# A change to a kernel

A Trainium2 kernel in Tile for eight cores. Each change is traced through the code before it is run; then its result is given, and at the end why.

## The inputs

From the reference program:

~~~python
D_MODEL = 1024
BATCH = 1
SEQ = 2048
DEPTH = 1
N_MIXERS = 3
EPS = 1e-6
CONV_WIDTH = 3
E_CONV = 2 * D_MODEL
HEAD_DIM = 64
ATT_HEADS = D_MODEL // HEAD_DIM
E_ATT = ATT_HEADS * HEAD_DIM
DILATION_PATTERNS = ((128, 1), (512, 4), (2048, 16))
N_DIL_GROUPS = len(DILATION_PATTERNS)
ATT_BLOCK = 128
REL_BUCKETS = 32
REL_MAX_DIST = 2048
NEG_INF = -1e30
E_SSM = D_MODEL
SSM_GROUP = 16
SSM_GROUPS = E_SSM // SSM_GROUP
SSM_STATE = 64
DT_MIN = 0.001
DT_MAX = 0.1
kernel_name = 'hybrid_conv_dilattn_s5_adaln_trunk'
_drawn_inputs = setup_float32
def setup_float32(seed: int = 0) -> dict:
    key = jax.random.key(0)
    ks = iter(jax.random.split(key, 64))
    def nrm(shape, scale):
        return jax.random.normal(next(ks), shape, jnp.float32) * scale
    D = D_MODEL
    inp = {}
    inp['x'] = nrm((BATCH, SEQ, D), 1.0)
    inp['c'] = nrm((BATCH, D), 1.0)
    inp['rel_bias'] = nrm((REL_BUCKETS, N_DIL_GROUPS * ATT_HEADS), 0.1)
    inp['final_g'] = 1.0 + nrm((D,), 0.01)
    def ada(prefix):
        inp[prefix + 'ada_w'] = nrm((D, 3 * D), 0.5 * D ** -0.5)
        inp[prefix + 'ada_b'] = nrm((3 * D,), 0.01)
    def conv_layer(prefix):
        ada(prefix)
        inp[prefix + 'w_in'] = nrm((D, 4 * E_CONV), D ** -0.5)
        inp[prefix + 'conv_w'] = nrm((CONV_WIDTH, E_CONV), CONV_WIDTH ** -0.5)
        inp[prefix + 'conv_b'] = nrm((E_CONV,), 0.01)
        inp[prefix + 'w_out'] = nrm((E_CONV, D), E_CONV ** -0.5)
    conv_layer('l0_')
    ada('l1_')
    inp['l1_w_in'] = nrm((D, (3 * N_DIL_GROUPS + 1) * E_ATT), D ** -0.5)
    inp['l1_w_out'] = nrm((E_ATT, D), E_ATT ** -0.5)
    ada('l2_')
    inp['l2_w_in'] = nrm((D, 2 * E_SSM), D ** -0.5)
    inp['l2_log_dt'] = jax.random.uniform(next(ks), (SSM_GROUPS,), jnp.float32, math.log(DT_MIN), math.log(DT_MAX))
    inp['l2_lambda_re'] = -0.5 + nrm((SSM_GROUPS, SSM_STATE), 0.01)
    inp['l2_lambda_im'] = math.pi * jnp.arange(SSM_STATE, dtype=jnp.float32)[None, :] + nrm((SSM_GROUPS, SSM_STATE), 0.01)
    inp['l2_b_re'] = nrm((SSM_GROUPS, SSM_STATE, SSM_GROUP), (2 * SSM_GROUP) ** -0.5)
    inp['l2_b_im'] = nrm((SSM_GROUPS, SSM_STATE, SSM_GROUP), (2 * SSM_GROUP) ** -0.5)
    inp['l2_c_re'] = nrm((SSM_GROUPS, SSM_GROUP, SSM_STATE), SSM_STATE ** -0.5)
    inp['l2_c_im'] = nrm((SSM_GROUPS, SSM_GROUP, SSM_STATE), SSM_STATE ** -0.5)
    inp['l2_d_skip'] = nrm((E_SSM,), 1.0)
    inp['l2_w_glu'] = nrm((E_SSM, E_SSM), E_SSM ** -0.5)
    inp['l2_b_glu'] = nrm((E_SSM,), 0.01)
    inp['l2_w_out'] = nrm((E_SSM, D), E_SSM ** -0.5)
    conv_layer('l3_')
    return inp
def setup_float32(seed=0):
    import zlib
    import numpy as np
    out = dict(_drawn_inputs(seed))
    spreads = {}
    factors = {'final_g': 35.599, 'l0_ada_b': 5.339, 'l0_conv_b': 26.422}
    for name, (base, spread) in spreads.items():
        noise = np.random.default_rng([zlib.crc32(name.encode()), seed]).standard_normal(out[name].shape)
        drawn = base * np.exp(spread * noise) if base else spread * noise
        out[name] = jnp.asarray(drawn.astype(out[name].dtype))
    for name, factor in factors.items():
        out[name] = (out[name] * factor).astype(out[name].dtype)
    return out
def setup_inputs():
    return {k: jnp.asarray(v).astype(jnp.bfloat16) for k, v in setup_float32(0).items()}
~~~

## The kernel

This version passes the check below.

~~~python
import numpy as np
import concourse.bass as bass
import concourse.tile as tile
from concourse import mybir
from concourse.libnrt import get_dma_mask_from_physical, logical_to_physical_core_id, PhysicalAddress
ACT = mybir.ActivationFunctionType
ALU = mybir.AluOpType
ENG = mybir.EngineType
BF = mybir.dt.bfloat16
F32 = mybir.dt.float32
GROUPS = [list(range(8))]
D, S, E = 1024, 2048, 2048
ROWS = S // 8
HALO = 2
NH = ROWS + HALO
KT = D // 128
ET = E // 128
EPS = 1e-6
CW = 256
NL = CW // 128
NARM = 512
EARLY_W = 2
SUBS = ((0, 64), (64, 64), (128, 32), (160, 32), (192, 32), (224, 32))
HC = 16
def input_shard_spec():
    return {"l0_ada_w": (None, ("core_a", "core_b", "hbm")), "l0_ada_b": (("core_a", "core_b", "hbm"),)}
def kernel(tc, ins, outs):
    nc = tc.nc
    x, c, fg = ins["x"], ins["c"], ins["final_g"]
    ada_w, ada_b = ins["l0_ada_w"], ins["l0_ada_b"]
    w_in, conv_w, conv_b, w_out = ins["l0_w_in"], ins["l0_conv_w"], ins["l0_conv_b"], ins["l0_w_out"]
    xf = x[0]
    outf = outs[0][0]
    mask_d = nc.inline_tensor(np.repeat((np.arange(8) > 0).astype(np.float32)[:, None], 128, axis=1), "mask_c")
    def after(inst, *deps):
        for d in deps:
            tc.add_manual_dep(inst.ins, d.ins.name, mybir.DependencyInfo(mybir.DependencyClass.Sync, mybir.DependencyReason.DATA), reason="queue order")
    with (
        tc.tile_pool(name="const", bufs=1) as cp,
        tc.tile_pool(name="wts", bufs=4) as wp,
        tc.tile_pool(name="work", bufs=2) as kp,
        tc.tile_pool(name="psum", bufs=8, space=bass.MemoryType.PSUM) as pp,
    ):
        def ps():
            return pp.tile([128, 512], F32, name="ps", tag="ps")
        zero = cp.tile([128, 512], BF, name="zero")
        ones = cp.tile([1, 128], BF, name="ones")
        dum = cp.tile([1, 2], F32, name="dum")
        eps_t = cp.tile([128, 1], F32, name="eps_t")
        ident = cp.tile([128, 128], BF, name="ident")
        b16 = cp.tile([16, 2, 8], F32, name="b16")
        c_sb = cp.tile([8, 128], BF, name="c_sb")
        ada_sb = cp.tile([128, KT, 384], BF, name="ada_sb")
        adb_sb = cp.tile([1, 384], BF, name="adb_sb")
        x_sb = cp.tile([128, 2, D], BF, name="x_sb")
        xh_sb = cp.tile([16, 128], BF, name="xh_sb")
        mask = cp.tile([128, 1], F32, name="mask")
        rows_sb = cp.tile([64, 128], BF, name="rows_sb")
        wo = cp.tile([128, ET, D], BF, name="wo")
        g_q = {64: cp.tile([128, 512], BF, name="g_q64"), 32: cp.tile([128, 256], BF, name="g_q32")}
        sc = cp.tile([128, 8], BF, name="sc")
        mine = cp.tile([1, 384], BF, name="mine")
        every = cp.tile([1, 8, 384], BF, name="every")
        ss = cp.tile([128, 2], F32, name="ss")
        sh = cp.tile([16, 1], F32, name="sh")
        sd = cp.tile([128, 2], F32, name="sd")
        shd = cp.tile([16, 1], F32, name="shd")
        rs = cp.tile([128, 2], F32, name="rs")
        rsh = cp.tile([16, 1], F32, name="rsh")
        junk = cp.tile([128, D], BF, name="junk")
        junk2 = cp.tile([128, D], BF, name="junk2")
        xn = cp.tile([128, 2, D], BF, name="xn")
        xhn = cp.tile([16, 128], BF, name="xhn")
        xhT = cp.tile([128, HALO, KT], F32, name="xhT")
        modc = cp.tile([128, 2, KT], F32, name="modc")
        hT = cp.tile([128, KT, HC + ROWS], BF, name="hT")
        t1 = cp.tile([128, HALO, KT], F32, name="t1")
        cv = cp.tile([128, 64], F32, name="cv")
        gate_bc = cp.tile([128, D], BF, name="gate_bc")
        yT = cp.tile([128, ET, ROWS], BF, name="yT")
        gats = [cp.tile([128, 8, D * r // 128], BF, name=f"gat{i}") for i, (_, r) in enumerate(SUBS)]
        mg = {r: cp.tile([128, 128], F32, name=f"mg{r}") for r in (64, 32)}
        with tc.manual_schedule(engines={ENG.PE, ENG.Activation, ENG.DVE, ENG.Pool, ENG.SP}):
            nc.vector.memset(zero[:], 0.0)
            nc.vector.memset(dum[:], 1.0)
            nc.vector.memset(ones[:], 1.0)
            nc.vector.memset(eps_t[:], EPS)
            nc.gpsimd.memset(ident[:], 1.0)
            nc.gpsimd.affine_select(out=ident[:], in_=ident[:], pattern=[[-1, 128]], compare_op=ALU.is_equal, fill=0.0, base=0, channel_multiplier=1)
            nc.gpsimd.memset(b16[:], 1.0)
            nc.gpsimd.affine_select(out=b16[:], in_=b16[:], pattern=[[-8, 2], [0, 8]], compare_op=ALU.is_ge, fill=0.0, base=0, channel_multiplier=1)
            nc.gpsimd.affine_select(out=b16[:], in_=b16[:], pattern=[[8, 2], [0, 8]], compare_op=ALU.is_ge, fill=0.0, base=7, channel_multiplier=-1)
            pid = nc.sync.partition_id()
            nc.scalar.dma_start(out=c_sb[:], in_=c[0].rearrange("(k p) -> k p", p=128))
            adv = ada_w.rearrange("(k p) n -> p k n", p=128)
            for h in range(2):
                nc.scalar.dma_start(out=ada_sb[:, 4 * h:4 * h + 4], in_=adv[:, 4 * h:4 * h + 4])
            nc.scalar.dma_start(out=adb_sb[:], in_=ada_b.rearrange("(o n) -> o n", o=1))
            hrow = nc.sync.snap((pid * ROWS + (S - HALO)) % S)
            nc.sync.dma_start(out=x_sb[:, 0, :], in_=xf[bass.ds(pid * ROWS, 128), :])
            nc.sync.dma_start(out=x_sb[:, 1, :], in_=xf[bass.ds(pid * ROWS + 128, 128), :])
            nc.sync.dma_start(out=xh_sb[:], in_=xf[bass.ds(hrow, HALO), :].rearrange("h (k p) -> (h k) p", p=128))
            nc.sync.dma_start(out=mask[:], in_=mask_d[bass.ds(pid, 1), :].rearrange("o p -> p o"))
            nc.scalar.activation(dum[:, 0:1], dum[:, 0:1], ACT.Silu)
            pw = ps()
            def spin(n):
                for _ in range(n):
                    nc.tensor.matmul(pw[:], lhsT=zero[:, 0:128], rhs=zero[:], start=True, stop=True)
            spin(3)
            wv = w_in.rearrange("(k p) (q e) -> p k q e", p=128, q=4)
            w_tiles = []
            late = []
            def load_chunk(j):
                wt = wp.tile([128, KT, 4, CW], BF, name="wt", tag="wt")
                sl = slice(j * CW, (j + 1) * CW)
                if j == 0:
                    for k in range(KT):
                        i = nc.sync.dma_start(out=wt[:, k], in_=wv[:, k, :, sl])
                        if k >= EARLY_W:
                            late.append(i)
                else:
                    for q in range(4):
                        nc.sync.dma_start(out=wt[:, :, q, :], in_=wv[:, :, q, sl])
                w_tiles.append(wt)
            load_chunk(0)
            nc.sync.dma_start(out=rows_sb[0:48, :], in_=conv_w.rearrange("t (e p) -> (t e) p", p=128))
            nc.sync.dma_start(out=rows_sb[48:64, :], in_=conv_b.rearrange("(e p) -> e p", p=128))
            load_chunk(1)
            load_chunk(2)
            load_chunk(3)
            for r in (64, 32):
                n = D * r // 128
                for q in range(128 // r):
                    nc.sync.dma_start(out=g_q[r][q * r:(q + 1) * r, :], in_=fg[q * n:(q + 1) * n].rearrange("(o n) -> o n", o=1).broadcast_to([r, n]))
            wov = w_out.rearrange("(e p) d -> p e d", p=128)
            def load_wo(h):
                nc.sync.dma_start(out=wo[:, 4 * h:4 * h + 4, :], in_=wov[:, 4 * h:4 * h + 4, :])
            for j in range(4, E // CW):
                if j in (5, 7):
                    load_wo((j - 5) // 2)
                load_chunk(j)
            load_wo(2)
            load_wo(3)
            pc = ps()
            pcb = pc[:].bitcast(BF)
            nc.tensor.transpose(pcb[:, 0:8], c_sb[:], ident[0:8, 0:8])
            nc.scalar.activation(sc[:], pcb[:, 0:8], ACT.Silu)
            nc.scalar.activation(dum[:, 1:2], dum[:, 0:1], ACT.Sqrt)
            spin(3)
            pm = ps()
            for k in range(KT):
                nc.tensor.matmul(pm[0:1, 0:384], lhsT=sc[:, k:k + 1], rhs=ada_sb[:, k], start=(k == 0), stop=False)
                if k == KT // 2 - 1:
                    spin(3)
            nc.tensor.matmul(pm[0:1, 0:384], lhsT=ones[0:1, 0:1], rhs=adb_sb[:], start=False, stop=True)
            psh, ph, pmod = ps(), ps(), ps()
            pts = [ps(), ps()]
            def transpose(t):
                for k in range(KT):
                    c0 = (k % 4) * ROWS + t * 128
                    nc.tensor.transpose(pts[k // 4][:].bitcast(BF)[:, c0:c0 + 128], xn[:, t, k * 128:(k + 1) * 128], ident[:])
            nc.vector.scalar_tensor_tensor(junk[:], x_sb[:, 0, :], 1.0, x_sb[:, 0, :], op0=ALU.mult, op1=ALU.mult, accum_out=ss[:, 0:1])
            nc.scalar.activation(sd[:, 0:1], ss[:, 0:1], ACT.Sqrt, bias=eps_t[:], scale=1.0 / D)
            nc.scalar.activation(junk2[:], x_sb[:, 1, :], ACT.Square, accum_out=ss[:, 1:2])
            nc.scalar.activation(sd[:, 1:2], ss[:, 1:2], ACT.Sqrt, bias=eps_t[:], scale=1.0 / D)
            nc.vector.tensor_copy(mine[:], pm[0:1, 0:384])
            with tc.collective(replica_groups=GROUPS, shared_outs=[every[:]], sems=1) as cc:
                (recv,) = cc.sems
                inc = cc.remote_dma_broadcast_einops(every[:], mine[:], remote_sem=recv, repeat="R p n -> S p R n")
                trig = cc.last_trigger
                cc.wait_inc(recv, inc, acquire=[every[:]])
            for i in late:
                after(i, trig)
            nc.vector.reciprocal(rs[:, 0:1], sd[:, 0:1])
            nc.vector.tensor_scalar(xn[:, 0, :], x_sb[:, 0, :], rs[:, 0:1], None, op0=ALU.mult)
            spin(2)
            transpose(0)
            nc.vector.scalar_tensor_tensor(junk[0:16, 0:128], xh_sb[:], 1.0, xh_sb[:], op0=ALU.mult, op1=ALU.mult, accum_out=sh[:])
            nc.tensor.matmul(psh[0:16, 0:1], lhsT=b16[:].rearrange("p a b -> p (a b)"), rhs=sh[:], start=True, stop=True)
            nc.scalar.activation(shd[:], psh[0:16, 0:1], ACT.Sqrt, bias=eps_t[0:16, :], scale=1.0 / D)
            ev = every[:].rearrange("p r n -> p (r n)")
            for k in range(KT):
                for j in range(2):
                    nc.tensor.matmul(pmod[:, j * KT + k:j * KT + k + 1], lhsT=ev[0:1, j * D + k * 128:j * D + (k + 1) * 128], rhs=ones[0:1, 0:1], start=True, stop=True)
            nc.vector.reciprocal(rs[:, 1:2], sd[:, 1:2])
            nc.vector.tensor_scalar(xn[:, 1, :], x_sb[:, 1, :], rs[:, 1:2], None, op0=ALU.mult)
            transpose(1)
            pmv = pmod[:, 0:16].rearrange("p (j k) -> p j k", j=2)
            shm = cp.tile([128, KT], F32, name="shm")
            nc.vector.tensor_scalar(modc[:, 1], pmv[:, 1], 1.0, None, op0=ALU.add)
            nc.vector.tensor_copy(modc[:, 0], pmv[:, 0])
            nc.vector.reciprocal(rsh[:], shd[:])
            nc.vector.tensor_scalar(xhn[:], xh_sb[:], rsh[:, 0:1], None, op0=ALU.mult)
            phb = ph[:].bitcast(BF)
            nc.tensor.transpose(phb[:, 0:16], xhn[:], ident[0:16, 0:16])
            def bc(ap):
                return ap.unsqueeze(1).broadcast_to([128, HALO, KT])
            for k in range(KT):
                src = pts[k // 4][:].bitcast(BF)[:, (k % 4) * ROWS:(k % 4 + 1) * ROWS]
                if k < 4:
                    nc.vector.tensor_scalar(hT[:, k, HC:], src, modc[:, 1, k:k + 1], modc[:, 0, k:k + 1], op0=ALU.mult, op1=ALU.add)
                else:
                    nc.scalar.activation(hT[:, k, HC:], src, ACT.Identity, bias=modc[:, 0, k:k + 1], scale=modc[:, 1, k:k + 1])
                if k == 0:
                    nc.vector.tensor_scalar(shm[:], modc[:, 0], mask[:, 0:1], None, op0=ALU.mult)
                    nc.vector.tensor_scalar(xhT[:], phb[:, 0:16].rearrange("p (h k) -> p h k", h=HALO), mask[:, 0:1], None, op0=ALU.mult)
                    nc.vector.tensor_tensor(t1[:], xhT[:], bc(modc[:, 1]), op=ALU.mult)
                    nc.vector.tensor_tensor(hT[:, :, HC - HALO:HC].rearrange("p k h -> p h k"), t1[:], bc(shm[:]), op=ALU.add)
            nc.scalar.activation(dum[:, 1:2], dum[:, 0:1], ACT.Silu)
            def finish(e, pu, pgc, pgz):
                gcs = kp.tile([128, NH], F32, name="gcs")
                nc.scalar.copy(gcs[:], pgc[:, 0:NH])
                v = kp.tile([128, NH], F32, name="v")
                nc.vector.tensor_tensor(v[:], pu[:, 0:NH], gcs[:], op=ALU.mult)
                t0 = kp.tile([128, ROWS], F32, name="t0")
                nc.scalar.activation(t0[:], v[:, 0:ROWS], ACT.Identity, bias=cv[:, 48 + e:49 + e], scale=cv[:, e:e + 1])
                t1_ = kp.tile([128, ROWS], F32, name="t1_")
                nc.vector.scalar_tensor_tensor(t1_[:], v[:, 1:1 + ROWS], cv[:, 16 + e:17 + e], t0[:], op0=ALU.mult, op1=ALU.add)
                t2_ = kp.tile([128, ROWS], BF, name="t2_")
                nc.vector.scalar_tensor_tensor(t2_[:], v[:, 2:2 + ROWS], cv[:, 32 + e:33 + e], t1_[:], op0=ALU.mult, op1=ALU.add)
                sz = kp.tile([128, ROWS], F32, name="sz")
                nc.scalar.activation(sz[:], pgz[:, ROWS:2 * ROWS], ACT.Silu)
                gz = kp.tile([128, ROWS], BF, name="gz")
                nc.vector.tensor_tensor(gz[:], pgz[:, 0:ROWS], sz[:], op=ALU.mult)
                nc.vector.tensor_tensor(yT[:, e, :], gz[:], t2_[:], op=ALU.mult)
            def gate_wo(e0, e1):
                for e in range(e0, e1):
                    nc.vector.tensor_tensor(wo[:, e, :], wo[:, e, :], gate_bc[:], op=ALU.mult)
            def mm(dst, wt, k, q, l, start, stop, cols, **kw):
                nc.tensor.matmul(dst, lhsT=wt[:, k, q, l * 128:(l + 1) * 128], rhs=hT[:, k, cols], start=start, stop=stop, **kw)
            gates = {9: (0, 2), 10: (2, 4), 12: (4, 6), 13: (6, 8), 14: (8, 12), 15: (14, 16)}
            full, body = slice(HC - HALO, HC + ROWS), slice(HC, HC + ROWS)
            for j in range(E // CW):
                wt = w_tiles[j]
                if j == 0:
                    banks = [(ps(), ps(), ps()) for _ in range(NL)]
                    for k in range(KT):
                        a, z = k == 0, k == KT - 1
                        for l in range(NL):
                            pu, pgc, pgz = banks[l]
                            mm(pu[:, 0:NH], wt, k, 0, l, a, z, full)
                            mm(pgc[:, 0:NH], wt, k, 1, l, a, z, full)
                            mm(pgz[:, 0:ROWS], wt, k, 2, l, a, z, body)
                            mm(pgz[:, ROWS:], wt, k, 3, l, False, z, body, skip_group_check=True)
                    cvp = ps()
                    cvb = cvp[:].bitcast(BF)
                    nc.tensor.transpose(cvb[:, 0:64], rows_sb[0:64, :], ident[0:64, 0:64])
                    nc.vector.tensor_copy(cv[:], cvb[:, 0:64])
                    for l in range(NL):
                        finish(l, *banks[l])
                else:
                    for l in range(NL):
                        pu, pgc, pgz = ps(), ps(), ps()
                        for q, dst, cols in ((0, pu[:, 0:NH], full), (1, pgc[:, 0:NH], full), (2, pgz[:, 0:ROWS], body), (3, pgz[:, ROWS:], body)):
                            for k in range(KT):
                                mm(dst, wt, k, q, l, k == 0, k == KT - 1, cols)
                        e = j * NL + l
                        if e == 15:
                            gate_wo(12, 14)
                        finish(e, pu, pgc, pgz)
                        if e in gates:
                            gate_wo(*gates[e])
                if j == 2:
                    for r in (64, 32):
                        g = 128 // r
                        first = mg[r][:, 0:r]
                        nc.gpsimd.tensor_copy(first, ident[:, 0:r])
                        for b in range(1, g):
                            nc.gpsimd.tensor_tensor(first, first, ident[:, b * r:(b + 1) * r], op=ALU.add)
                        for b in range(1, g):
                            nc.gpsimd.tensor_copy(mg[r][:, b * r:(b + 1) * r], first)
                if j == 3:
                    for h in range(2):
                        pg = ps()
                        nc.tensor.matmul(pg[:], lhsT=ones[0:1, :], rhs=ev[0:1, 2 * D + h * 512:2 * D + (h + 1) * 512], start=True, stop=True)
                        nc.scalar.copy(gate_bc[:, h * 512:(h + 1) * 512], pg[:])
            nc.scalar.activation(dum[:, 1:2], dum[:, 0:1], ACT.Sqrt)
            def project(i, mid):
                r0, r = SUBS[i]
                t, c0 = r0 // 128, r0 % 128
                g, n = 128 // r, D * r // 128
                po = ps()
                for e in range(-1, ET):
                    if e == 6 and mid is not None:
                        mid()
                    for q in range(g):
                        lhsT = ident[:, c0:c0 + r] if e < 0 else yT[:, e, r0:r0 + r]
                        rhs = x_sb[:, t, q * n:(q + 1) * n] if e < 0 else wo[:, e, q * n:(q + 1) * n]
                        nc.tensor.matmul(po[q * r:(q + 1) * r, 0:n], lhsT=lhsT, rhs=rhs, start=(e < 0), stop=(e == ET - 1))
                s0 = cp.tile([128, 1], F32, name=f"s0_{i}")
                og = cp.tile([128, n], F32, name=f"og_{i}")
                nc.scalar.activation(junk2[:, 0:n], po[:, 0:n], ACT.Square, accum_out=s0[:])
                nc.vector.tensor_tensor(og[:], po[:, 0:n], g_q[r][:], op=ALU.mult)
                def scale():
                    st = cp.tile([128, 1], F32, name=f"st_{i}")
                    rstd = cp.tile([128, 1], F32, name=f"rstd_{i}")
                    pq = ps()
                    nc.tensor.matmul(pq[:, 0:1], lhsT=mg[r][:], rhs=s0[:, 0:1], start=True, stop=True)
                    nc.scalar.activation(st[:], pq[:, 0:1], ACT.Sqrt, bias=eps_t[:], scale=1.0 / D)
                    nc.vector.reciprocal(rstd[:], st[:])
                    nc.vector.tensor_scalar(gats[i][:, 0, :], og[:], rstd[:, 0:1], None, op0=ALU.mult)
                return scale
            mid = None
            for i in range(len(SUBS)):
                mid = project(i, mid)
            mid()
        outv = outf.rearrange("(k s) d -> s k d", s=ROWS)
        slots = [g[:, 1:8, :] for g in gats]
        with tc.collective(replica_groups=GROUPS, shared_outs=slots, sems=len(SUBS)) as cc:
            for arm in tc.SwitchCoreId([ENG.Pool, ENG.SP], n=NARM):
                rank = arm.logical % 8
                phys = [logical_to_physical_core_id(arm.logical - rank + k, arm.node_id_4, trn_type="TRN2") for k in range(8)]
                if rank == 0:
                    inc = sum(bin(get_dma_mask_from_physical(p, phys[0])).count("1") for p in phys[1:])
                    cc.wait_entry_barrier(synchronizes=slots)
                    for i, (r0, r) in enumerate(SUBS):
                        n = D * r // 128
                        cc.wait_inc(cc.sems[i], inc, acquire=[slots[i]])
                        for q in range(128 // r):
                            nc.sync.dma_start(out=outv[r0:r0 + r, :, q * n:(q + 1) * n], in_=gats[i][q * r:(q + 1) * r])
                else:
                    pa = PhysicalAddress.from_phys(phys[0])
                    m = get_dma_mask_from_physical(phys[rank], phys[0])
                    for i in range(len(SUBS)):
                        cc.remote_dma(gats[i][:, rank, :], gats[i][:, 0, :], remote_sem=cc.sems[i], pid=pa.pnc, routing_id=pa.rid, dma_engine_mask=m)
~~~

## The check

Each version is built for the chip and then run in the instruction-level simulator with its race detector on. The run must end, and the outputs must be finite and agree with the reference within bounds. A version can fail by a data race, a semaphore race, a deadlock, NaN or inf, wrong values, a read of memory that it has not written, or a refusal by the build. The simulator fills memory that was never written with NaN and refuses most reads of bytes that still belong to an earlier tile. Tile gives a tile its slot at its first write; tiles of one tag take their slots in the order in which the code first writes them, while other ready work may be reordered; a deadlock over slots is found when the kernel is built.

## Change 1, to the kernel above

~~~diff
--- before.py
+++ after.py
@@ -79,7 +79,7 @@
         gate_bc = cp.tile([128, D], BF, name="gate_bc")
         yT = cp.tile([128, ET, ROWS], BF, name="yT")
         gats = [cp.tile([128, 8, D * r // 128], BF, name=f"gat{i}") for i, (_, r) in enumerate(SUBS)]
-        mg = {r: cp.tile([128, 128], F32, name=f"mg{r}") for r in (64, 32)}
+        mg = {r: cp.tile([128, r], F32, name=f"mg{r}") for r in (64, 32)}
         with tc.manual_schedule(engines={ENG.PE, ENG.Activation, ENG.DVE, ENG.Pool, ENG.SP}):
             nc.vector.memset(zero[:], 0.0)
             nc.vector.memset(dum[:], 1.0)
@@ -97,9 +97,9 @@
                 nc.scalar.dma_start(out=ada_sb[:, 4 * h:4 * h + 4], in_=adv[:, 4 * h:4 * h + 4])
             nc.scalar.dma_start(out=adb_sb[:], in_=ada_b.rearrange("(o n) -> o n", o=1))
             hrow = nc.sync.snap((pid * ROWS + (S - HALO)) % S)
+            nc.sync.dma_start(out=xh_sb[:], in_=xf[bass.ds(hrow, HALO), :].rearrange("h (k p) -> (h k) p", p=128))
             nc.sync.dma_start(out=x_sb[:, 0, :], in_=xf[bass.ds(pid * ROWS, 128), :])
             nc.sync.dma_start(out=x_sb[:, 1, :], in_=xf[bass.ds(pid * ROWS + 128, 128), :])
-            nc.sync.dma_start(out=xh_sb[:], in_=xf[bass.ds(hrow, HALO), :].rearrange("h (k p) -> (h k) p", p=128))
             nc.sync.dma_start(out=mask[:], in_=mask_d[bass.ds(pid, 1), :].rearrange("o p -> p o"))
             nc.scalar.activation(dum[:, 0:1], dum[:, 0:1], ACT.Silu)
             pw = ps()
@@ -147,22 +147,23 @@
             nc.scalar.activation(sc[:], pcb[:, 0:8], ACT.Silu)
             nc.scalar.activation(dum[:, 1:2], dum[:, 0:1], ACT.Sqrt)
             spin(3)
+            psh, ph, pmod = ps(), ps(), ps()
             pm = ps()
             for k in range(KT):
                 nc.tensor.matmul(pm[0:1, 0:384], lhsT=sc[:, k:k + 1], rhs=ada_sb[:, k], start=(k == 0), stop=False)
-                if k == KT // 2 - 1:
-                    spin(3)
             nc.tensor.matmul(pm[0:1, 0:384], lhsT=ones[0:1, 0:1], rhs=adb_sb[:], start=False, stop=True)
-            psh, ph, pmod = ps(), ps(), ps()
             pts = [ps(), ps()]
             def transpose(t):
                 for k in range(KT):
                     c0 = (k % 4) * ROWS + t * 128
                     nc.tensor.transpose(pts[k // 4][:].bitcast(BF)[:, c0:c0 + 128], xn[:, t, k * 128:(k + 1) * 128], ident[:])
-            nc.vector.scalar_tensor_tensor(junk[:], x_sb[:, 0, :], 1.0, x_sb[:, 0, :], op0=ALU.mult, op1=ALU.mult, accum_out=ss[:, 0:1])
+            def sumsq(out_acc, src, scratch):
+                nc.vector.scalar_tensor_tensor(scratch, src, 1.0, src, op0=ALU.mult, op1=ALU.mult, accum_out=out_acc)
+            sb = cp.tile([128, 2], F32, name="sb")
+            sumsq(sh[:], xh_sb[:], junk[0:16, 0:128])
+            nc.scalar.activation(junk2[:], x_sb[:, 0, :], ACT.Square, accum_out=ss[:, 0:1])
             nc.scalar.activation(sd[:, 0:1], ss[:, 0:1], ACT.Sqrt, bias=eps_t[:], scale=1.0 / D)
-            nc.scalar.activation(junk2[:], x_sb[:, 1, :], ACT.Square, accum_out=ss[:, 1:2])
-            nc.scalar.activation(sd[:, 1:2], ss[:, 1:2], ACT.Sqrt, bias=eps_t[:], scale=1.0 / D)
+            nc.scalar.activation(junk2[:, 512:], x_sb[:, 1, 512:], ACT.Square, accum_out=ss[:, 1:2])
             nc.vector.tensor_copy(mine[:], pm[0:1, 0:384])
             with tc.collective(replica_groups=GROUPS, shared_outs=[every[:]], sems=1) as cc:
                 (recv,) = cc.sems
@@ -171,28 +172,32 @@
                 cc.wait_inc(recv, inc, acquire=[every[:]])
             for i in late:
                 after(i, trig)
+            sumsq(sb[:, 0:1], x_sb[:, 1, 0:512], junk[:, 0:512])
+            nc.vector.tensor_scalar(sb[:, 1:2], sb[:, 0:1], 1.0 / D, EPS, op0=ALU.mult, op1=ALU.add)
+            nc.scalar.activation(sd[:, 1:2], ss[:, 1:2], ACT.Sqrt, bias=sb[:, 1:2], scale=1.0 / D)
             nc.vector.reciprocal(rs[:, 0:1], sd[:, 0:1])
             nc.vector.tensor_scalar(xn[:, 0, :], x_sb[:, 0, :], rs[:, 0:1], None, op0=ALU.mult)
-            spin(2)
-            transpose(0)
-            nc.vector.scalar_tensor_tensor(junk[0:16, 0:128], xh_sb[:], 1.0, xh_sb[:], op0=ALU.mult, op1=ALU.mult, accum_out=sh[:])
             nc.tensor.matmul(psh[0:16, 0:1], lhsT=b16[:].rearrange("p a b -> p (a b)"), rhs=sh[:], start=True, stop=True)
             nc.scalar.activation(shd[:], psh[0:16, 0:1], ACT.Sqrt, bias=eps_t[0:16, :], scale=1.0 / D)
+            spin(5)
+            transpose(0)
             ev = every[:].rearrange("p r n -> p (r n)")
             for k in range(KT):
                 for j in range(2):
                     nc.tensor.matmul(pmod[:, j * KT + k:j * KT + k + 1], lhsT=ev[0:1, j * D + k * 128:j * D + (k + 1) * 128], rhs=ones[0:1, 0:1], start=True, stop=True)
             nc.vector.reciprocal(rs[:, 1:2], sd[:, 1:2])
             nc.vector.tensor_scalar(xn[:, 1, :], x_sb[:, 1, :], rs[:, 1:2], None, op0=ALU.mult)
+            nc.vector.reciprocal(rsh[:], shd[:])
+            nc.vector.tensor_scalar(xhn[:], xh_sb[:], rsh[:, 0:1], None, op0=ALU.mult)
             transpose(1)
+            phb = ph[:].bitcast(BF)
+            nc.tensor.transpose(phb[:, 0:16], xhn[:], ident[0:16, 0:16])
             pmv = pmod[:, 0:16].rearrange("p (j k) -> p j k", j=2)
             shm = cp.tile([128, KT], F32, name="shm")
+            nc.scalar.activation(shm[:], pmv[:, 0], ACT.Copy, scale=mask[:, 0:1])
             nc.vector.tensor_scalar(modc[:, 1], pmv[:, 1], 1.0, None, op0=ALU.add)
             nc.vector.tensor_copy(modc[:, 0], pmv[:, 0])
-            nc.vector.reciprocal(rsh[:], shd[:])
-            nc.vector.tensor_scalar(xhn[:], xh_sb[:], rsh[:, 0:1], None, op0=ALU.mult)
-            phb = ph[:].bitcast(BF)
-            nc.tensor.transpose(phb[:, 0:16], xhn[:], ident[0:16, 0:16])
+            nc.vector.tensor_scalar(xhT[:], phb[:, 0:16].rearrange("p (h k) -> p h k", h=HALO), mask[:, 0:1], None, op0=ALU.mult)
             def bc(ap):
                 return ap.unsqueeze(1).broadcast_to([128, HALO, KT])
             for k in range(KT):
@@ -202,8 +207,6 @@
                 else:
                     nc.scalar.activation(hT[:, k, HC:], src, ACT.Identity, bias=modc[:, 0, k:k + 1], scale=modc[:, 1, k:k + 1])
                 if k == 0:
-                    nc.vector.tensor_scalar(shm[:], modc[:, 0], mask[:, 0:1], None, op0=ALU.mult)
-                    nc.vector.tensor_scalar(xhT[:], phb[:, 0:16].rearrange("p (h k) -> p h k", h=HALO), mask[:, 0:1], None, op0=ALU.mult)
                     nc.vector.tensor_tensor(t1[:], xhT[:], bc(modc[:, 1]), op=ALU.mult)
                     nc.vector.tensor_tensor(hT[:, :, HC - HALO:HC].rearrange("p k h -> p h k"), t1[:], bc(shm[:]), op=ALU.add)
             nc.scalar.activation(dum[:, 1:2], dum[:, 0:1], ACT.Silu)
@@ -228,7 +231,7 @@
                     nc.vector.tensor_tensor(wo[:, e, :], wo[:, e, :], gate_bc[:], op=ALU.mult)
             def mm(dst, wt, k, q, l, start, stop, cols, **kw):
                 nc.tensor.matmul(dst, lhsT=wt[:, k, q, l * 128:(l + 1) * 128], rhs=hT[:, k, cols], start=start, stop=stop, **kw)
-            gates = {9: (0, 2), 10: (2, 4), 12: (4, 6), 13: (6, 8), 14: (8, 12), 15: (14, 16)}
+            gates = {7: (0, 1), 8: (1, 3), 9: (3, 5), 10: (5, 7), 11: (7, 9), 12: (9, 11), 13: (11, 13), 14: (13, 16)}
             full, body = slice(HC - HALO, HC + ROWS), slice(HC, HC + ROWS)
             for j in range(E // CW):
                 wt = w_tiles[j]
@@ -255,21 +258,16 @@
                             for k in range(KT):
                                 mm(dst, wt, k, q, l, k == 0, k == KT - 1, cols)
                         e = j * NL + l
-                        if e == 15:
-                            gate_wo(12, 14)
                         finish(e, pu, pgc, pgz)
                         if e in gates:
                             gate_wo(*gates[e])
                 if j == 2:
                     for r in (64, 32):
                         g = 128 // r
-                        first = mg[r][:, 0:r]
-                        nc.gpsimd.tensor_copy(first, ident[:, 0:r])
+                        nc.gpsimd.tensor_copy(mg[r][:], ident[:, 0:r])
                         for b in range(1, g):
-                            nc.gpsimd.tensor_tensor(first, first, ident[:, b * r:(b + 1) * r], op=ALU.add)
-                        for b in range(1, g):
-                            nc.gpsimd.tensor_copy(mg[r][:, b * r:(b + 1) * r], first)
-                if j == 3:
+                            nc.gpsimd.tensor_tensor(mg[r][:], mg[r][:], ident[:, b * r:(b + 1) * r], op=ALU.add)
+                if j == 1:
                     for h in range(2):
                         pg = ps()
                         nc.tensor.matmul(pg[:], lhsT=ones[0:1, :], rhs=ev[0:1, 2 * D + h * 512:2 * D + (h + 1) * 512], start=True, stop=True)
@@ -295,7 +293,8 @@
                     st = cp.tile([128, 1], F32, name=f"st_{i}")
                     rstd = cp.tile([128, 1], F32, name=f"rstd_{i}")
                     pq = ps()
-                    nc.tensor.matmul(pq[:, 0:1], lhsT=mg[r][:], rhs=s0[:, 0:1], start=True, stop=True)
+                    for q in range(g):
+                        nc.tensor.matmul(pq[q * r:(q + 1) * r, 0:1], lhsT=mg[r][:], rhs=s0[:, 0:1], start=True, stop=True)
                     nc.scalar.activation(st[:], pq[:, 0:1], ACT.Sqrt, bias=eps_t[:], scale=1.0 / D)
                     nc.vector.reciprocal(rstd[:], st[:])
                     nc.vector.tensor_scalar(gats[i][:, 0, :], og[:], rstd[:, 0:1], None, op0=ALU.mult)
~~~

### Trace

**1. Hunks.**
- (a) `mg[r]` becomes `[128, r]` F32.
- (b) The `xh_sb` load moves to the front of the SP loads.
- (c) `psh, ph, pmod = ps(), ps(), ps()` moves ahead of `pm`; a mid-loop `spin(3)` goes.
- (d) Row sums of squares: `sh` first on DVE, x row-tile 0 on ACT, row-tile 1 split into columns 512: (ACT, `ss[:,1:2]`) and 0:512 (DVE, new `sb`).
- (e) After the collective: `sb[:,1:2]`, the `sd[:,1:2]` Sqrt with that bias, the `psh` matmul before `spin(5)` and `transpose(0)`, and `xhn` and its transpose earlier.
- (f) `shm` comes from ACT reading `pmv[:,0]`; `xhT` moves before the hT loop.
- (g) A new `gates` map; the `e == 15` special case goes.
- (h) The `mg` build is shortened; `gate_bc` is built at j == 1.
- (i) The `pq` matmul becomes a loop over q.

**2. (a), (h), (i): does the narrow `mg` still give each row's total?** For r=32, g=4, `mg[32][p, j]` starts as `ident[:, 0:32]`, then adds `ident[:, 32:64]`, `[:, 64:96]` and `[:, 96:128]`, so it is 1 where p % 32 == j. All columns are written. In `matmul(pq[q*r:(q+1)*r, 0:1], lhsT=mg[r][:], rhs=s0[:, 0:1])`, K=128, M=32, N=1; output partition q*32+j receives the sum of s0 over p ≡ j mod 32. That is the sum over the four column blocks of row j, which is what the wide matrix gave. For r=64, q=0,1 fill 0..63 and 64..127. All 128 partitions of column 0 are written before the Sqrt reads them.

**3. Does a later `start=True` in that bank harm an earlier q?** The Trainium skill's PSUM page says a first matmul clears bits, not data, over the bank and the quadrants written. q=1 with r=32 touches partitions 32..63 only, and each group is a single matmul. Nothing accumulates later, so the sums stand. Start partitions are 0/32/64/96, which are legal column tiles; `po[q * r:(q + 1) * r, 0:n]` uses the same positions. The new operands are fp32; the skill names a forced col_grp for float32r, not for plain fp32. Even a set of bits across more quadrants would not alter these one-matmul groups. A builder rule against fp32 there is not visible, and a small doubt remains.

**4. (b): SP order.** `hrow` is snapped before its first use. SP then issues xh, x0, x1, mask, chunk 0 with k=0,1, then k=2 waiting on `trig`. `trig` needs `mine`, which needs `pm`, and the DVE work in front of it is now `sumsq(sh[:], xh_sb[:], ...)`. That input's load is first on SP, ahead of the late ones. `pm` needs c, ada and adb from the ACT queue. The chain closes without a cycle.

**5. (c): PSUM slots.** Slots go at first write, not at `ps()`. First writes in the new code: pw, pc, pm, psh, pts0, pts1, pmod, ph. That is eight tiles for `bufs=8`, so none of them waits for a release, though pw stays alive to `spin(5)`. The next six are the j=0 banks. Which releases do they need? pw ends at `spin(5)`, pc at the Silu, pm at `mine`, psh at `shd`, and pts0 and pts1 at the hT loop on DVE and ACT. pmod ends at modc and shm, ph at xhT. All of those readers depend only on PE work ahead of the banks, so PE blocked at the first bank does not block them. `cvp` is the seventh and likely draws on pmod or ph. No slot deadlock.

**6. (d), (e): is the split norm right?** `ss[:,1:2]` = sum over columns 512..1023. `sb[:,0:1]` = sum over 0..511. `sb[:,1:2]` = sb0/1024 + EPS. Sqrt(ss1/1024 + sb1) is the full mean square plus EPS. Each of `sb`'s columns is written before its reader, on DVE for the first and across DVE to ACT for the second, where Tile places the semaphore. `[128,1]` F32 is a legal bias. The two SBUF inputs of each `sumsq` start at partition 0. The row-tile 0 sum is now `ACT.Square` with accumulation, the same quantity.

**7. Scratch overlap.** `junk[0:16, 0:128]` and `junk[:, 0:512]` are both written on DVE and read by nobody; `junk2` and `junk2[:, 512:]` both on ACT. These are write-after-write on one engine, tracked by Tile.

**8. Cross-engine order as a cycle?** DVE: sh, mine, sb0, sb1, rs0, xn0, rs1, xn1, rsh, xhn, modc, xhT. ACT: Square x0, sd0, Square x1, sd1, shd, shm, hT. PE: pm, psh, spin, transpose(0), pmod, transpose(1), ph. sd1 needs sb1, which needs only DVE work before it. shd needs psh, which needs sh, first on DVE. rsh needs shd, ahead of shm on ACT. transpose(0) needs xn0, which needs sd0. shm needs pmod and mask, and PE reaches pmod after xn0 alone. The peers' wait on `recv` needs each core's `mine`, which uses none of the later steps. Every edge points backward.

**9. (f): `shm` on ACT.** `nc.scalar.activation(shm[:], pmv[:, 0], ACT.Copy, scale=mask[:, 0:1])` gives shift × mask, equal to the removed `modc[:,0]` × mask. The ScalarE page allows a per-partition pointer scale, and copy is in every table set. Could its read of the pmod bank meet DVE's modc reads? The skill's PSUM page counts read against read as a collision, but Tile serializes same-bank pairs of two engines. `xhT` reads `ph` after its transpose, with the same expression as before; t1 and hT's halo columns 14..15 follow, after modc.

**10. (g), (h): gates.** Ranges: 0-1, 1-3, 3-5, 5-7, 7-9, 9-11, 11-13, 13-16. Each e from 0 to 15 is scaled exactly once, so dropping the `e == 15` case loses nothing. `gate_bc` is written after j=1 (e=2,3), before the first use at e=7. `ev` was received earlier, and pmod already reads it.

**11. Do earlier gates block on `wo` loads?** Gate e=7 needs rows 0: `load_wo(0)` follows chunk 4, which waits for chunk 0's slot. Gate e=9 needs row 4: `load_wo(1)` follows chunk 6, which waits for j=2's matmuls. Gate e=11 needs row 8: `load_wo(2)` follows chunk 7, which waits for j=3's matmuls, finished on PE before finish(7). Gate e=14 needs rows 13..15, issued right after. Even if dependencies covered the whole `wo` tile, gate 7 would wait only for j=3's matmuls, which precede finish(7). All program-order loads precede all gates, and `project` reads after them. No stall is permanent.

**12. Space.** `mg` falls from 1024 to 384 bytes per partition; `sb` adds 32 (8, padded). The sum shrinks.

**13. Weighing.** No fault was found in values, order, slots or coverage. The riskiest new access is the fp32 `pq[q * r:(q + 1) * r, 0:1]` at nonzero column tiles; the single-shot groups and legal starts 32/64/96 close it, save for an unseen builder rule. Next is the ACT read of `pmod`, ordered by Tile's bank tracking. The forecast is that the version passes.

Verdict before the run: it passes the check (chance of passing: 88 in 100).

### Result

The version passed the check.

## Why change 1 passed

A near version read memory that it had not written, or went out of bounds:

~~~text
concourse.bass_interp.WorkerFailure: Worker process crashed during simulation: 1 (exit code 1), 2 (exit code 1), 3 (exit code 1), 4 (exit code 1), 5 (exit code 1), 6 (exit code 1), 7 (exit code 1), 8 (exit code 1)
Worker 1 raised RuntimeError: Attempt to read data for sbuf tensor gate_bc_140 (id: 40) accessed memory that's uninitialized
(The other workers' errors are in this exception's `raised`, and on stderr.)
~~~

From that version to this one:

~~~diff
--- before.py
+++ after.py
@@ -268,5 +268,5 @@
                         for b in range(1, g):
                             nc.gpsimd.tensor_tensor(mg[r][:], mg[r][:], ident[:, b * r:(b + 1) * r], op=ALU.add)
-                if j == 3:
+                if j == 1:
                     for h in range(2):
                         pg = ps()
~~~

The easiest place to break was the earlier gating. The new map starts `gates = {7: (0, 1), ...`, so `gate_wo(0, 1)` multiplies by `gate_bc[:]` during j=3, at l=1 (e = 3*2+1 = 7). That call sits inside the `for l in range(NL)` loop, ahead of the `if j == ...` block that fills `gate_bc`. The line that keeps it right is `if j == 1:`. Both 512-column halves are copied after e=2 and e=3, and j=2 lies between them and the first read.

The near version differs only in having `if j == 3:` there. Its two `nc.scalar.copy(gate_bc[:, ...], pg[:])` are issued after e=7's gate. The first read of `gate_bc` therefore has no earlier writer to wait for. Its message says that `gate_bc_140` "accessed memory that's uninitialized"; the only read of that tile that the code places before the two copies is that `gate_wo(0, 1)`.

In the passing kernel before the change, `j == 3` was safe because the first gate was `9: (0, 2)`, in j=4. The rule comes from the code's order, and the message confirms it: a read that the code places before the first write of its tile has no earlier writer to wait for, and here the simulator refused it as uninitialized. The reading core's `ev` is already received, since the pmod matmuls read it earlier.

The trace in hindsight. The forecast was right. Step 10 decided it: `gate_bc` is written after e=2,3 and first used at e=7.

Step 8 is false twice, without changing the outcome. "sb1, which needs only DVE work before it": the copy to `mine`, which its DVE list names ahead of `sb0`, waits for PE's `pm`, and the `sb` sumsq reads `x_sb`, which a DMA loads. "PE reaches pmod after xn0 alone": those matmuls also read `ev`, so they wait for `recv`, and PE passes psh, which needs `sh`. All these edges still point backward.

Step 5's "draws on pmod or ph" for `cvp` was a wrong guess. Step 13 ranked the fp32 `pq` column tiles riskiest; the `gate_bc` read was the sharper risk.

The result settles step 3's doubt for the build and simulator; the chip was not run.

To carry over. When a change moves a tile's first use earlier in an unrolled loop, check the exact iteration and position of that use against the block that first writes the tile, including whether that block stands after the inner loop.
